# Decoder layers: gated recurrence, several attention kinds, and seven-product feed-forward networks

A Trainium2 kernel in Tile, and a series of changes to it. Each change is traced through the code, then its result is given.

The kernel keeps the residual stream transposed in `xT` and runs projections, attention and feed-forward layers over 512 tokens. The fp32 operands of the projections and the feed-forward matmuls are split into a high and a low `F32R` part, `mm3` forms three products per tile on PE, and the feed-forward matmuls use a seven-product block scheme in `gemm7`. A `Weaver` advances an estimated PE time and interleaves delayed generators, so the code order follows that clock. `manual_schedule` fixes the PE order to the code order, while Activation, DVE, Pool and the DMAs are placed by the scheduler, which also inserts the semaphores. The `Gemm` weights pass through two `raw` slots and four `wh`/`wl` slots, and PSUM through eight `b` banks.

## The inputs

The reference program's inputs, by name, type and shape:

~~~text
x: float32 [1, 512, 1024]
norm_mix: float32 [1, 1024]
w_in: float32 [1, 1024, 3352]
q_norm: float32 [1, 64]
k_norm: float32 [1, 3, 64]
cmp_pos_k: float32 [1, 32, 64]
cmp_pos_v: float32 [1, 32, 64]
cmp_k_w1: float32 [1, 2048, 128]
cmp_k_w2: float32 [1, 128, 64]
cmp_v_w1: float32 [1, 2048, 128]
cmp_v_w2: float32 [1, 128, 64]
hgrn_lb_logits: float32 [2, 512]
hgrn_o_norm: float32 [1, 128]
w_out: float32 [1, 1024, 1024]
norm_ffn: float32 [1, 1024]
w_gate_up: float32 [1, 1024, 5632]
w_down: float32 [1, 2816, 1024]
positions_2: int32 [1, 512]
attn_norm_2: float32 [2, 1024]
ffn_norm_2: float32 [2, 1024]
w_gate_up_2: float32 [2, 1024, 5632]
w_down_2: float32 [2, 2816, 1024]
da_w_qkv_2: float32 [1, 1024, 3072]
da_q_norm_2: float32 [1, 2, 64]
da_k_norm_2: float32 [1, 2, 64]
da_lambda_2: float32 [1, 4, 64]
da_subln_2: float32 [1, 128]
da_w_o_2: float32 [1, 1024, 1024]
kv_norm_2: float32 [1024]
w_kv_2: float32 [1024, 512]
k_norm_2: float32 [64]
sw_w_q_2: float32 [1, 1024, 1024]
sw_q_norm_2: float32 [1, 64]
sw_sinks_2: float32 [1, 16]
sw_w_o_2: float32 [1, 1024, 1024]
~~~

## The kernel

This version passes the check below. Parts that the changes do not touch are left out, as marked.

~~~python
import heapq
import math
from contextlib import ExitStack
import numpy as np
import concourse.bass as bass
import concourse.tile as tile
from concourse import mybir
F32 = mybir.dt.float32
F32R = mybir.dt.float32r
I32 = mybir.dt.int32
U8 = mybir.dt.uint8
AF = mybir.ActivationFunctionType
ALU = mybir.AluOpType
AX = mybir.AxisListType
PSUM = bass.MemoryType.PSUM
P = 128
RAW = 2
SLOTS = 9
T7B = 1
LS = [2.0, 2.0]
LA = [3]
APART = [8]
TD = [3, 1]
LT = [6.0, 6.0]
KD = 1
AHEAD = 3
LO_POOL = [4]
PM_DA = 4
PM_N = 6
L1 = [2.0]
L2 = [1.3]
L3 = [5.5]
L4 = [3.5]
LK = [12.0]
LQ = [9.0]
LO = [5.6, 2.8]
LIMIT = [5, 3, 3]
RATIO = [0.65, 1.0, 2.0, 0.8]
T = 512
NB = T // P
D = 1024
DT = D // P
FF = 2816
FT = FF // P
NEG = -1e30
EPS = 1e-6
C_Q, C_KC, C_KS, C_GATE, C_HQ, C_HF, C_HI, C_HG = 0, 512, 768, 1280, 1304, 1816, 2328, 2840
def shape_constants():
# ... lines 49 to 69 left out
    f = np.concatenate([ident, causal, cmp_add, cmp_mul, swa, np.tile(inv[None], (P, 1))], 1)
    return {"c_f32": np.ascontiguousarray(f), "c_lev": np.ascontiguousarray(lev)}
class Weaver:
    def __init__(self):
        self.t = 0.0
        self.q = []
        self.n = 0
    def spawn(self, gen, delay=0.0):
        heapq.heappush(self.q, (self.t + delay, self.n, gen))
        self.n += 1
# ... lines 80 to 87 left out
    def due(self):
        while self.step():
            pass
    def idle(self):
        if self.q:
            self.t = max(self.t, self.q[0][0])
    def run(self, gen):
        for _ in gen:
            self.due()
    def until(self, cond):
        while not cond():
            if not self.step():
                assert self.q
                self.idle()
# ... lines 102 to 106 left out
        def wrap(g):
            yield from g
            live[0] -= 1
# ... lines 110 to 131 left out
    def flush(self):
        while self.q:
            if not self.step():
                self.idle()
def seq(*gens):
    for g in gens:
        yield from g
def emit(ctx, tc, I, out, stop=None):
    nc = tc.nc
    pe, act, dve, pool = nc.tensor, nc.scalar, nc.vector, nc.gpsimd
    W = Weaver()
    def opened(name, bufs=1, space=None, side="left"):
        if space is not None:
            return tc.tile_pool(name=name, bufs=bufs, reuse_waits="tile", space=space)
        return tc.tile_pool(name=name, bufs=bufs, reuse_waits="tile", side=side)
    cp = ctx.enter_context(opened("cp"))
    xp = ctx.enter_context(opened("xp"))
    wp = ctx.enter_context(opened("wp"))
    sm_ = ctx.enter_context(opened("small", 4))
    pp = ctx.enter_context(opened("pp", 8, PSUM))
    ctx.enter_context(tc.manual_schedule(engines={mybir.EngineType.PE}))
    def bank():
        return pp.tile([P, 512], F32, name="b", tag="b")
    def mmr(o, l, r, n, start, stop, **kw):
        W.t += max(0.109, n * 0.000423) if n >= 256 else 0.213
        return pe.matmul(o, l, r, start=start, stop=stop, **kw)
    def mmf(o, l, r, n, start=True, stop=True):
        W.t += max(0.215, n * 0.0017)
        return pe.matmul(o, l, r, start=start, stop=stop)
    def tr(o, i):
        W.t += 0.109
        k = i.shape[0]
        return pe.transpose(o, i, ident[:k, :k])
    def mm3(o, a, b, n, first, last, **kw):
        (ah, al), (bh, bl) = a, b
        mmr(o, ah, bh, n, first, False, **kw)
        mmr(o, ah, bl, n, False, False, **kw)
        mmr(o, al, bh, n, False, last, **kw)
    pieces, subs = [], []
    state = {"dma": 0, "split": 0, "lo": 0}
    parts = {}
    OPERANDS = ("A11", "A12", "S1", "A22", "S2", "S4", "S3")
    LATE = (0, 2, 1, 3)
    class Gemm:
        def __init__(s, w, segs, kts, kind):
            s.N = sum(n for _, n in segs)
            s.w, s.segs, s.kts, s.kind = w, segs, kts, kind
            N, n = s.N, len(kts)
            s.groups = []
            if kind == "s":
                pieces.append((s, 0, n))
                first = len(subs)
                for o in OPERANDS:
                    subs.append((len(pieces) - 1, o, n // 2 * P))
                s.groups = [first + i for i in range(7)]
                return
            kpp = 2048 // N if N in (256, 512) else 4
            spp = max(1, 512 // N)
            for p0 in range(0, n, kpp):
                k = min(kpp, n - p0)
                pieces.append((s, p0, k))
                for s0 in range(0, k, 2):
                    g = []
                    for s1 in range(s0, min(k, s0 + 2), spp):
                        sk = min(spp, k - s1)
                        subs.append((len(pieces) - 1, s1 * N, sk * N))
                        g.append((len(subs) - 1, sk))
                    s.groups.append((p0 + s0, g))
    def load(i):
        g, p0, k = pieces[i]
        N = g.N
        raw = wp.tile([P, 2048], F32, name="raw", tag="raw", bufs=RAW)
# ... lines 204 to 210 left out
    def operand(pi, name):
# ... lines 212 to 214 left out
        if name == "A11":
            t_ = wp.tile([P, 512], F32, name="S1", tag="S1", bufs=1)
            parts["S1", pi] = t_[:, :k // 2 * P].rearrange("p (a m) -> p a m", m=P)
            pool.tensor_add(parts["S1", pi], a21, a22)
            pool.tensor_sub(a21, a11, a21)
        if name == "A12":
            pool.tensor_sub(a11, parts["S1", pi], a11)
        if name == "S1":
            pool.tensor_sub(a12, a12, a11)
        return {"A11": a11, "A12": a12, "S2": a11, "S1": parts["S1", pi], "S3": a21, "S4": a12, "A22": a22}[name]
    def need(i, base):
        while state["split"] <= min(base + AHEAD, len(subs) - 1):
            j = state["split"]
            pi, o, n = subs[j]
            while state["dma"] <= min(pi + RAW - 1, len(pieces) - 1):
                load(state["dma"])
                state["dma"] += 1
            h = wp.tile([P, 512], F32R, name="wh", tag="wh", bufs=AHEAD + 1)
            l = wp.tile([P, 512], F32R, name="wl", tag="wl", bufs=AHEAD + 1)
            hv, lv = h[:, :n], l[:, :n]
            if isinstance(o, str):
                src = operand(pi, o)
                hv, lv = (t_.rearrange("p (a m) -> p a m", m=P) for t_ in (hv, lv))
                eng = dve
            else:
                src = parts["raw", pi][:, o:o + n]
                state["lo"] += 1
                eng = pool if state["lo"] % LO_POOL[0] == 0 else dve
            act.activation(hv, src, AF.Copy)
            eng.tensor_sub(lv, src, hv.bitcast(F32))
            parts[j] = (h, l)
            state["split"] += 1
        return parts[i]
    def gemm(g, xs, evac, apart=False):
        N, n = g.N, len(g.kts)
        def done(j, b):
            r = evac(j, b)
            if r is not None:
                W.spawn(r, 0.0)
        if g.kind == "w":
            nj = N // P
            ps = [bank() for _ in range(nj)]
            if apart:
                grp = [x for _, gr in g.groups for x in gr]
                for j in range(nj):
                    k0 = 0
                    for si, sk in grp:
                        h, l = need(si, grp[0][0])
                        for s in range(sk):
                            sl = slice(s * N + j * P, s * N + (j + 1) * P)
                            mm3(ps[j], (h[:, sl], l[:, sl]), xs(k0 + s), T, k0 + s == 0, k0 + s == n - 1)
                        k0 += sk
                        if k0 == n:
                            done(j, ps[j])
                        yield 0
                return
            for p0, grp in g.groups:
                k0 = p0
                for si, sk in grp:
                    h, l = need(si, si)
                    for j in range(nj):
                        for s in range(sk):
                            sl = slice(s * N + j * P, s * N + (j + 1) * P)
                            mm3(ps[j], (h[:, sl], l[:, sl]), xs(k0 + s), T, k0 + s == 0, k0 + s == n - 1)
                        if k0 + sk == n:
                            done(j, ps[j])
                        yield 0
                    k0 += sk
        else:
            ps = [bank() for _ in range(NB)]
            for p0, grp in g.groups:
                ws = []
                for si, sk in grp:
                    h, l = need(si, grp[0][0])
                    ws += [(h[:, s * N:(s + 1) * N], l[:, s * N:(s + 1) * N]) for s in range(sk)]
                for tb in range(NB):
                    for s, w_ in enumerate(ws):
                        xh_, xl_ = xs(p0 + s)
                        tsl = slice(tb * P, (tb + 1) * P)
                        mm3(ps[tb][:, :N], (xh_[:, tsl], xl_[:, tsl]), w_, N, p0 + s == 0, p0 + s == n - 1)
                    if p0 + len(ws) == n:
                        done(tb, ps[tb])
                    yield 0
    def gemm7(g, xs, evac, late=False):
        X, Y, Z, V = (bank() for _ in range(4))
        nj = len(g.kts) // 2
        plan = ((X, "B11", True, "p1"), (Y, "B21", True, "c11"), (Z, "T1", True, "p5"), (V, "T4", True, "p4"),
                (X, "T2", False, "u2"), (Z, "B22", False, "c12"), (X, "T3", False, "u3"))
        def product(i, a0, a1):
            b, opn, first, event = plan[i]
            h, l = need(g.groups[i], g.groups[0] if late and i < 4 else g.groups[i])
            for a in range(a0, a1):
                sl = slice(a * P, (a + 1) * P)
                mm3(b[:, :256], (h[:, sl], l[:, sl]), xs(opn, a), 256, first and a == 0, a == nj - 1,
                    skip_group_check=True)
            if a1 == nj:
                evac(event, b[:, :256])
        steps = [(i, 0, nj) for i in range(7)]
        if late:
            steps = [(i, a0, a1) for a0, a1 in ((0, LA[0]), *((a, a + 1) for a in range(LA[0], nj))) for i in LATE]
            steps += [(i, 0, nj) for i in range(7) if i not in LATE]
        for i, a0, a1 in steps:
            product(i, a0, a1)
            yield 0
    w_in, w_out = I["w_in"][0], I["w_out"][0]
    k8 = list(range(DT))
    G = {}
    G["kc1"] = Gemm(w_in, [(C_KC, 256), (C_GATE, 24)], k8, "x")
# ... lines 323 to 329 left out
    def two_parts(name, w):
        for part in range(2):
            for d0 in range(0, DT, 2):
                G[name, part, d0] = Gemm(w, [(d0 * P, 256)], list(range(4 * part, 4 * part + 4)), "w")
    CH = ((0, 2), (2, 5), (5, 8), (8, 11))
    def ffn_order():
        for ci, (p0, p1) in enumerate(CH):
            for p_ in range(p0, p1):
                yield "g", p_
                if p_ == p0 and ci:
                    yield "d", ci - 1
                yield "u", p_
        yield "d", len(CH) - 1
    def ffn_plan(name, gu, dn):
        for what, i in ffn_order():
            if what == "d":
                for d0 in range(0, DT, 2):
                    G[name, "d", i, d0] = Gemm(dn, [(d0 * P, 256)], list(range(2 * CH[i][0], 2 * CH[i][1])), "s")
            else:
                G[name, what, i] = Gemm(gu, [((FF if what == "u" else 0) + i * 256, 256)], k8, "s")
# ... lines 350 to 364 left out
    def push(name):
        st = ExitStack()
        rights.append(st)
        return st.enter_context(opened(name, side="right"))
    def pop():
        rights.pop().close()
    inp = push("in1")
    xinp = push("xin")
    xt = [xinp.tile([P, D], F32, name=f"xt{b}") for b in range(NB)]
    cf = cp.tile([P, 128 + 512 + 128 + 128 + 256 + 32], F32, name="cf")
# ... lines 375 to 383 left out
    ones = cp.tile([P, 1], F32, name="ones")
    dve.memset(ones, 1.0)
    mhalf = cp.tile([P, 64], F32, name="mhalf")
    dve.memset(mhalf, -0.5)
    prow = xinp.tile([P, P], F32, name="prow")
    dve.memset(prow, 0.0)
    PR = {}
# ... lines 391 to 406 left out
    pT = cp.tile([P, P], F32, name="pT")
    def pcol(name, k=0, n=1):
        return pT[:, PR[name] + k:PR[name] + k + n]
    def bcast(ap, n):
        return bass.AP(tensor=ap.tensor, offset=ap.offset, ap=[[0, P], [1, n]])
    def rms_pow(o, ss, mul, n, eps=EPS):
        t_ = sm_.tile([P, n], F32, name="rp", tag=f"rp{n}")
        dve.tensor_scalar(t_, ss, mul, eps, op0=ALU.mult, op1=ALU.add)
        pool.tensor_tensor(o, t_, mhalf[:, :n], op=ALU.pow)
    class Act:
        def __init__(s, pl, bufs=4):
            s.pl, s.bufs = pl, bufs
            s.t = [None, None]
        def half(s, i):
            if s.t[i] is None:
                s.t[i] = [s.pl.tile([P, DT // 2, T], F32R, name="ah", tag="a", bufs=s.bufs) for _ in range(2)]
            return s.t[i]
        def part(s, k, n=1):
            h, l = s.half(k // 4)
            k %= 4
            return h[:, k:k + n], l[:, k:k + n]
        def __call__(s, k):
            h, l = s.half(k // 4)
            return h[:, k % 4], l[:, k % 4]
    class Act7:
        SLOT = {"B11": 0, "B21": 1, "B22": 2, "T1": 3, "T2": 4, "T3": 5, "T4": 6}
        def __init__(s, pl, n, tmp):
            s.h, s.l = (pl.tile([P, n, 7 * 256], F32R, name="o7", tag="o7" + x, bufs=1) for x in "hl")
            s.tmp = tmp
        def build(s, a, e, o, eng, delay=0.0):
            t_ = s.tmp.tile([P, 4, 256], F32, name="T7", tag="T7", bufs=T7B)
            b11, b12, b21, b22 = e[:, 0:256], e[:, 256:512], o[:, 0:256], o[:, 256:512]
            def put(sl, src):
                act.activation(s.h[:, a, sl], src, AF.Copy)
                dve.tensor_sub(s.l[:, a, sl], src, s.h[:, a, sl].bitcast(F32))
            put(slice(0, 256), b11)
            put(slice(256, 768), o)
            eng.tensor_sub(t_[:, 0], b12, b11)
            eng.tensor_sub(t_[:, 1], b22, t_[:, 0])
            eng.tensor_sub(t_[:, 2], b22, b12)
            eng.tensor_sub(t_[:, 3], b21, t_[:, 1])
            def sums():
                yield delay
                put(slice(768, 1792), t_.rearrange("p a t -> p (a t)"))
            if delay:
                W.spawn(sums())
            else:
                for _ in sums():
                    pass
        def __call__(s, name, a):
            sl = slice(s.SLOT[name] * 256, s.SLOT[name] * 256 + 256)
            return s.h[:, a, sl], s.l[:, a, sl]
    def split_act(a, d, src, gain):
        h, l = a(d)
        act.activation(h, src, AF.Copy, scale=gain)
        dve.scalar_tensor_tensor(l, src, gain, h.bitcast(F32), op0=ALU.mult, op1=ALU.subtract)
    xT = xp.tile([P, DT, T], F32, name="xT")
    class Norm:
        def __init__(s, ops, gains, tmp, seven=False):
            s.a, s.g, s.tmp, s.seven = ops, gains, tmp, seven
            s.rc = s.R = s.acc = None
            s.squares = 0
        def tile(s, d):
            if s.seven:
                t_ = s.tmp.tile([P, T], F32, name="ge", tag="ge", bufs=2)
                act.activation(t_, xT[:, d], AF.Copy, scale=s.g[0][:, d:d + 1])
                if d % 2 == 0:
                    s.e = t_
                else:
                    s.a[0].build(d // 2, s.e, t_, *((dve,) if d >= TD[0] else (pool, LT[0])))
            else:
                for a, g in zip(s.a, s.g):
                    split_act(a, d, xT[:, d], g[:, d:d + 1])
            if s.seven:
                W.spawn(s.square(d), LS[0] if d < DT - 1 else LS[1])
            else:
                for _ in s.square(d):
                    pass
        def square(s, d):
            if d == 0:
                s.acc = s.tmp.tile([P, T], F32, name="acc", tag="acc", bufs=1)
                act.activation(s.acc, xT[:, d], AF.Square)
            else:
                sq = s.tmp.tile([P, T], F32, name="sq", tag="sq", bufs=1)
                act.activation(sq, xT[:, d], AF.Square)
                (dve if d >= (TD[1] if s.seven else 6) else pool).tensor_add(s.acc, s.acc, sq)
            s.squares += 1
            return
            yield
        def finish(s):
            while s.squares < DT:
                yield 0.3
            yield 3.0
            ps = bank()
            for b in range(NB):
                mmf(ps[:, b:b + 1], s.acc[:, b * P:(b + 1) * P], ones, 1)
            rc = xp.tile([P, NB], F32, name="rc", tag="rc", bufs=2)
            rms_pow(rc, ps[:, :NB], 1.0 / D, NB)
            s.rc = rc
            if s.seven:
                yield 2.0
                s.spread(s.tmp)
        def spread(s, pl):
            ps = bank()
            for b in range(NB):
                mmf(ps[:, b * P:(b + 1) * P], s.rc[:, b:b + 1].to_broadcast([P, P]), ident, P)
            R = pl.tile([P, T], F32, name="R", tag="R", bufs=1)
            act.activation(R, ps, AF.Copy)
            s.R = R
        def ready(s):
            W.until(lambda: s.rc is not None and (s.R is not None or not s.seven))
    def residual(d0, nm):
        def f(j, ps):
            d = d0 + j
            dve.tensor_add(xT[:, d], xT[:, d], ps)
            if nm is not None:
                nm.tile(d)
        return f
    def residual7(d0, nm):
        e, o = xT[:, d0], xT[:, d0 + 1]
        half = {"p1": e[:, :256], "c11": e[:, :256], "p5": o[:, 256:], "u2": e[:, 256:], "p4": o[:, :256],
                "c12": e[:, 256:]}
        def f(event, ps):
            if event == "u3":
                ov = o.rearrange("p (l t) -> p l t", l=2)
                dve.tensor_add(ov, ov, ps[:, None, :].to_broadcast([P, 2, 256]))
            else:
                dve.tensor_add(half[event], half[event], ps)
            if nm is not None and event in ("c12", "u3"):
                nm.tile(d0 + (event == "u3"))
        return f
    def out_proj(name, xs, part, nm=None):
        for d0 in range(0, DT, 2):
            yield from gemm(G[name, part, d0], lambda k: xs(4 * part + k), residual(d0, nm), apart=(nm is not None and d0 >= APART[0]))
    def dump(stage):
        if stop != stage:
            return False
        W.flush()
        while rights:
            pop()
        for d in range(DT):
            nc.sync.dma_start(out[d * P:(d + 1) * P, :], xT[:, d])
        return True
    ev_turn = [0]
    def evac_copy(dst, src):
        ev_turn[0] += 1
        if ev_turn[0] % 2:
            act.activation(dst, src, AF.Copy)
        else:
            dve.tensor_copy(dst, src)
    ss0 = xp.tile([P, NB], F32, name="ss0")
# ... lines 558 to 571 left out
    for b in range(NB):
        junk = xinp.tile([P, D], F32, name="junk", tag="junk", bufs=1)
        act.activation(junk, xt[b], AF.Square, accum_out=ss0[:, b:b + 1])
    nm.rc = xp.tile([P, NB], F32, name="rc", tag="rc", bufs=2)
    rms_pow(nm.rc, ss0, 1.0 / D, NB)
    gqk = cp.tile([P, 3], F32, name="gqk")
    dve.tensor_scalar(gqk, pcol("k_norm", 0, 3), pcol("q_norm"), None, op0=ALU.mult)
    lba = cp.tile([P, 4], F32, name="lba")
    lbb = cp.tile([P, 4], F32, name="lbb")
    lt = cp.tile([P, 4], F32, name="lt")
# ... lines 582 to 585 left out
    og25 = cp.tile([P, 1], F32, name="og25")
    dve.tensor_scalar(og25, pcol("hgrn_o_norm"), 0.25, None, op0=ALU.mult)
    sub8 = cp.tile([P, 1], F32, name="sub8")
    dve.tensor_scalar(sub8, pcol("da_subln_2"), 0.8, None, op0=ALU.mult)
    cosT = cp.tile([P, NB, 32], F32, name="cosT")
    sinT = cp.tile([P, NB, 32], F32, name="sinT")
    posi = cp.tile([P, NB], I32, name="posi")
    pa = I["positions_2"]
    nc.scalar.dma_start(posi, bass.AP(tensor=pa.tensor, offset=pa.offset, ap=[[1, P], [P, NB]]))
    posf = cp.tile([P, NB], F32, name="posf")
    pool.tensor_copy(posf, posi)
    ang, kk, tmpr = (xinp.tile([P, NB, 32], F32, name=n_) for n_ in ("ang", "kk", "tmpr"))
    pool.tensor_mul(ang, posf[:, :, None].to_broadcast([P, NB, 32]), invf[:, None, :].to_broadcast([P, NB, 32]))
    MAGIC = 12582912.0
# ... lines 600 to 612 left out
    def stack_q(Qt, tpv):
        v = Qt.rearrange("p (a b) t -> p a b t", b=2)
        ev, od = v[:, :, 0, :], v[:, :, 1, :]
        act.activation(ev[0:64], tpv[0:64], AF.Copy)
        dve.tensor_sub(ev[64:128], tpv[0:64], ev[0:64].bitcast(F32))
        act.activation(od[64:128], tpv[64:128], AF.Copy)
        dve.tensor_sub(od[0:64], tpv[64:128], od[64:128].bitcast(F32))
    def scores(q, kh, kl, c0, n):
        ps = bank()
        mmr(ps[:, :n], q, kh[:, c0:c0 + n], n, True, False)
        mmr(ps[:, :n], q, kl[:, c0:c0 + n], n, False, True)
        return ps
    def masked_max(dst, ps, mask, mx):
        dve.tensor_tensor_reduce(out=dst, in0=ps, in1=mask, scale=1.0, scalar=-3e38,
                                 op0=ALU.add, op1=ALU.max, accum_out=mx)
    def transposed(pl, src, nb, bufs=3):
        tp = bank()
        for b in range(nb):
            tr(tp[:, b * P:(b + 1) * P], src[:, b * P:(b + 1) * P])
        pt = pl.tile([P, 512], F32, name="PT", tag="PT", bufs=bufs)
        evac_copy(pt[:, :nb * P], tp[:, :nb * P])
        return pt
    A = nm.a[0]
    ms = ExitStack()
    slots = ms.enter_context(opened("slots"))
    def slot(shape, name, dtype=F32):
        return slots.tile(shape, dtype, name=name, tag="a", bufs=SLOTS)
    mix = Act(slots, SLOTS)
    with ExitStack() as ns:
        npool = ns.enter_context(opened("np"))
        def first_R():
            yield 20.0
            nm.spread(npool)
        W.spawn(first_R())
        vtok = npool.tile([P, NB, 2, 2, 64], F32, name="vtok")
        KS, KHL = {}, []
        Q, QQ = [None] * NB, []
        lev = cp.tile([P, 8, P], U8, name="lev")
        def load_levels():
            levf = slot([P, 1024], "levf")
            nc.sync.dma_start(levf, I["c_lev"])
            yield 8.0
            pool.tensor_copy(lev.rearrange("p l n -> p (l n)"), levf)
        sq = npool.tile([P, NB, 8], F32, name="sq")
        nsq = npool.tile([P, NB, 8], F32, name="nsq")
        gates = npool.tile([P, NB, 8, 3], F32, name="gates")
        KC = npool.tile([P, 2, 32], F32, name="KC")
        VC = [npool.tile([P, 4, 64], F32, name=f"VC{g}") for g in range(2)]
        with ExitStack() as gs:
# ... lines 662 to 664 left out
            XX = [XXt[:, kv] for kv in range(2)]
            def ev_c(tb, ps):
                ct = gc_.tile([P, 4, 2, 64], F32, name="ct", tag="ct", bufs=2)
                act.activation(ct, ps[:, :256].rearrange("p (a d) -> p a d", a=4)[:, :, None, :]
                               .to_broadcast([P, 4, 2, 64]), AF.Copy, scale=nm.rc[:, tb:tb + 1])
                gt = sm_.tile([P, 24], F32, name="gt", tag="gt")
                hr = sm_.tile([P, 1], F32, name="hr", tag="hr")
# ... lines 672 to 689 left out
            def compress(kv, w1, w2):
# ... lines 691 to 693 left out
                w2t = gc_.tile([P, 64], F32, name="w2t", tag="w2t", bufs=2)
# ... lines 695 to 710 left out
                bia = sm_.tile([P, 1], F32, name="bia", tag="bia")
                dve.tensor_copy(bia, hps[:, 62:63])
                y = gc_.tile([P, 2, 32], F32, name="y", tag="cy", bufs=2)
                y2 = gc_.tile([P, 2, 32], F32, name="y2", tag="cy2", bufs=2)
# ... lines 715 to 721 left out
                if kv == 0:
                    hid = gc_.tile([P, 2, 32], F32, name="hidk")
# ... lines 724 to 728 left out
                    ck = gc_.tile([P, 2, 64], F32, name="ck")
                    cq = gc_.tile([P, 2, 64], F32, name="cq")
                    css = sm_.tile([P, 2], F32, name="css", tag="css")
                    crs = sm_.tile([P, 2], F32, name="crs", tag="crs")
# ... lines 733 to 737 left out
                    ckd = gc_.tile([P, 2, 2, 64], F32, name="ckd")
# ... lines 739 to 745 left out
                else:
                    hid = gc_.tile([P, 2, 4, 32], F32, name="hidv")
# ... lines 748 to 761 left out
            ktok = gp.tile([P, NB, 2, 2, 64], F32, name="ktok")
            def ev_kv(tb, ps):
                pv = ps.rearrange("p (a b c) -> p a b c", a=2, b=2)
                kd_ = ktok[:, tb].rearrange("p a g d -> p a (g d)")
                vd_ = vtok[:, tb].rearrange("p a g d -> p a (g d)")
                act.activation(kd_, pv[:, :, 0, :], AF.Copy, scale=nm.rc[:, tb:tb + 1])
                dve.tensor_scalar(vd_, pv[:, :, 1, :], nm.rc[:, tb:tb + 1], None, op0=ALU.mult)
            W.run(gemm(G["kv1"], A, ev_kv))
            def k_chain():
                kss = gp.tile([P, NB * 4], F32, name="kss")
                krs = gp.tile([P, NB * 4], F32, name="krs")
                kflat = ktok.rearrange("p b a g d -> p (b a g) d")
                kdup = gp.tile([P, NB * 4, 2, 64], F32, name="kdup")
# ... lines 775 to 796 left out
            def ev_q(tb, ps):
                qt = gq_.tile([P, 8, 64], F32, name="qt", tag="qt", bufs=2)
                qs = gq_.tile([P, 8, 64], F32, name="qs", tag="qs", bufs=2)
                qss = sm_.tile([P, 8], F32, name="qss", tag="qss")
# ... lines 801 to 820 left out
        def ev_hi(tb, ps):
            act.activation(hv[:, tb], ps, AF.Copy, scale=nm.rc[:, tb:tb + 1])
        def ev_f(h0):
            def f(j, ps):
                h = h0 + j
                t_ = tpool.tile([P, T], F32, name="t1", tag="t1")
                dve.tensor_mul(t_, ps, nm.R)
                act.activation(t_, t_, AF.Tanh, scale=0.5)
                pool.tensor_scalar(fT[:, h], t_, lba[:, h:h + 1], lbb[:, h:h + 1], op0=ALU.mult, op1=ALU.add)
            return f
        def ev_hq(h0):
            def f(j, ps):
                h = h0 + j
                t_ = tpool.tile([P, T], F32, name="t1", tag="t1")
                u_ = tpool.tile([P, T], F32, name="t2", tag="t2", bufs=1)
                dve.tensor_mul(t_, ps, nm.R)
                act.activation(u_, t_, AF.Tanh, scale=0.5)
                dve.scalar_tensor_tensor(qT[:, h], u_, 1.0, t_, op0=ALU.add, op1=ALU.mult)
            return f
        def nsa_block(qb):
            N = P * (qb + 1)
# ... lines 842 to 844 left out
            sums = sm_.tile([P, 3, 8], F32, name="sums", tag="sums")
            def combine(br, ob):
                cf_ = sm_.tile([P, 8], F32, name="cf", tag="cf")
# ... lines 848 to 851 left out
                if not acc:
                    acc.append(tpool.tile([P, 8, 64], F32, name="oacc", tag="oacc", bufs=2))
                    dve.tensor_mul(acc[0], ov, cb)
                else:
                    t_ = tpool.tile([P, 8, 64], F32, name="otmp", tag="otmp", bufs=1)
# ... lines 857 to 859 left out
            def finish():
                yield 3.0
                tp = bank()
                af = acc[0].rearrange("p h d -> p (h d)")
                for a in range(4):
                    tr(tp[:, a * P:(a + 1) * P], af[:, a * P:(a + 1) * P])
                tv = tp.rearrange("p (a t) -> p a t", a=4)
                o = qb * P
                mh, ml = mix.part(0, 4)
                act.activation(mh[:, :, o:o + P], tv, AF.Copy)
                dve.tensor_sub(ml[:, :, o:o + P], tv, mh[:, :, o:o + P].bitcast(F32))
            def compressed():
# ... lines 872 to 877 left out
                pc = tpool.tile([P, 8, 32], F32, name="pc", tag="pc", bufs=2)
                c8 = [P, 8, 32]
                dve.tensor_tensor(pc, sv, cadd[:, qb, None, :].to_broadcast(c8), op=ALU.add)
                mx = sm_.tile([P, 8], F32, name="mxc", tag="mxc")
# ... lines 882 to 898 left out
            def unit(br, h):
# ... lines 900 to 902 left out
                pm = tpool.tile([P, T], F32, name="pm", tag="pm", bufs=PM_N)
                mx = sm_.tile([P, 1], F32, name="mx", tag="mx", bufs=10)
                masked_max(pm[:, :N], sp[:, :N], cmask[:, T - N:T], mx)
                nb = sm_.tile([P, 1], F32, name="nb", tag="nb", bufs=10)
# ... lines 907 to 923 left out
            L = [lambda br=br, h=h: unit(br, h) for br in (1, 2) for h in range(8)]
# ... lines 925 to 931 left out
    with ExitStack() as gs:
# ... lines 933 to 935 left out
        def ev_hg(tb, ps):
            t_ = gp.tile([P, 512], F32, name="t1", tag="t1", bufs=2)
            u_ = gp.tile([P, 512], F32, name="t2", tag="t2", bufs=2)
            dve.tensor_scalar(t_, ps, nm.rc[:, tb:tb + 1], None, op0=ALU.mult)
            act.activation(u_, t_, AF.Tanh, scale=0.5)
            dve.scalar_tensor_tensor(sg[:, tb], u_, 1.0, t_, op0=ALU.add, op1=ALU.mult)
            n_hg.append(tb)
        def hgrn_head(h):
            q, f = qT[:, h], fT[:, h]
            kz = gp.tile([P, T], F32, name="kz", tag="kz", bufs=2)
            dve.tensor_scalar(kz, f, -1.0, 1.0, op0=ALU.mult, op1=ALU.add)
            at = gp.tile([P, 10, P], F32, name="at", tag="at", bufs=3)
            pool.memset(at[:, 0:4], 0.0)
            def level(l):
                lp = bank()
                for b in range(NB):
                    sl = slice(b * P, (b + 1) * P)
                    mmf(lp[:, sl], kz[:, sl], q[:, sl], P)
                dve.copy_predicated(at[:, 0:4], lev[:, l, None, :].to_broadcast([P, NB, P]),
                                    lp.rearrange("p (b t) -> p b t", b=NB))
# ... lines 956 to 960 left out
            F = f
            hseg = 1
            while hseg < 256:
# ... lines 964 to 970 left out
                Fn = gp.tile([P, ns_], F32, name=f"F{hseg}", tag=f"F{hseg}", bufs=2)
                dve.tensor_mul(Fn, Fv[:, :, 0], Fv[:, :, 1])
                F = Fn
# ... lines 974 to 990 left out
            def ablock(s, t):
                if s == t:
                    return at[:, s]
                if s // 2 == t // 2:
                    return at[:, 4 + s // 2]
                return at[:, 6 + 2 * s + (t - 2)]
# ... lines 997 to 1001 left out
            oss = sm_.tile([P, 4], F32, name="oss", tag="oss")
            rr = sm_.tile([P, 4], F32, name="rr", tag="rr")
            junk = gp.tile([P, 512], F32, name="junk", tag="junk", bufs=2)
# ... lines 1005 to 1007 left out
            on = gp.tile([P, 512], F32, name="on", tag="on", bufs=2)
# ... lines 1009 to 1020 left out
    def ffn_norm(gain):
        pop()
        pl = push("fin")
        return Norm([Act7(pl, DT // 2, pl)], [gain], pl, True)
# ... lines 1025 to 1030 left out
    def ffn(name, nm, make_next):
        A = nm.a[0]
        nxt = None
        with ExitStack() as fs:
            hp = fs.enter_context(opened("hid"))
            fp = fs.enter_context(opened("ffn"))
            ctile = lambda: fp.tile([P, T], F32, name="c", tag="c", bufs=6)
            gate = [None, None]
            H = [None]
            def tiles(post):
                st = {}
                def f(event, ps):
                    if event in ("p1", "u2"):
                        st[event] = fp.tile([P, 256], F32, name="pc", tag="pc", bufs=4)
                        act.activation(st[event], ps, AF.Copy)
                    elif event == "c11":
                        st["c1"] = ctile()
                        dve.tensor_add(st["c1"][:, :256], ps, st["p1"])
                    elif event == "c12":
                        dve.tensor_add(st["c1"][:, 256:], ps, st["u2"])
                        post(0, st["c1"])
                    elif event == "u3":
                        cv = st["c2"].rearrange("p (l t) -> p l t", l=2)
                        dve.tensor_add(cv, ps[:, None, :].to_broadcast([P, 2, 256]), cv)
                        post(1, st["c2"])
                    else:
                        if event == "p5":
                            st["c2"] = ctile()
                        act.activation(st["c2"][:, 256:] if event == "p5" else st["c2"][:, :256], ps, AF.Copy)
                return f
            def ev_g(j, c):
                nm.ready()
                dve.tensor_mul(c, c, nm.R)
                act.activation(c, c, AF.Silu)
                pool.tensor_mul(c, c, nm.R)
                gate[j] = c
            def ev_u(p_, last):
                u = []
                def f(j, c):
                    dve.tensor_mul(c, c, gate[j])
                    u.append(c)
                    if j:
                        H[0].build(p_, *u, *((dve,) if last else (pool, LT[1])))
                return f
            def to_tokens(d0):
                yield 2.0
                xo = fp.tile([P, NB, 256], F32, name="xo", tag="xo", bufs=2)
                for b0 in range(0, NB, 2):
                    ps = bank()
                    for b in range(2):
                        for j in range(2):
                            tr(ps[:, b * 256 + j * P:b * 256 + (j + 1) * P], xT[:, d0 + j, (b0 + b) * P:(b0 + b + 1) * P])
                    evac_copy(xo[:, b0:b0 + 2], ps.rearrange("p (b n) -> p b n", b=2))
                nc.sync.dma_start(out[:, d0 * P:(d0 + 2) * P].rearrange("(b p) n -> p b n", p=P), xo)
            for what, i in ffn_order():
                if what == "g":
                    W.run(gemm7(G[name, "g", i], A, tiles(ev_g), late=(i == 0)))
                elif what == "u":
                    ci = [c for c, (p0, p1) in enumerate(CH) if p0 <= i < p1][0]
                    if i == CH[ci][0]:
                        H[0] = Act7(hp, 3, fp)
                    W.run(gemm7(G[name, "u", i], A, tiles(ev_u(i - CH[ci][0], i == CH[-1][1] - 1))))
                else:
                    fin = i == len(CH) - 1
                    if fin:
                        pop()
                        if make_next:
                            nxt = make_next()
                    for d0 in range(0, DT, 2):
                        W.run(gemm7(G[name, "d", i, d0], H[0], residual7(d0, nxt)))
                        if fin and not make_next:
                            W.spawn(to_tokens(d0))
            if nxt is not None:
# ... lines 1104 to 1107 left out
    def da_norm():
        pl = push("dain")
        return Norm([Act(pl)], [pcol("attn_norm_2", 0, 8)], pl)
# ... lines 1111 to 1113 left out
    def rope_table(pl, name, gain, n):
        C = pl.tile([P, NB, n, 64], F32, name=name + "C")
        S = pl.tile([P, NB, n, 64], F32, name=name + "S")
# ... lines 1117 to 1127 left out
    def norm_rope(pl, ps, n, nv, C, S, tb, rcs):
        u = pl.tile([P, n, 64], F32, name="u", tag="u", bufs=2)
        act.activation(u.rearrange("p a d -> p (a d)"), ps, AF.Copy, scale=rcs)
        s2 = pl.tile([P, n, 64], F32, name="s2", tag="w_", bufs=1)
        ss = sm_.tile([P, n], F32, name="ssr", tag="ssr")
        act.activation(s2.rearrange("p a d -> p (a d)"), ps, AF.Square, scale=rcs)
        dve.tensor_reduce(ss, s2, AX.X, ALU.add)
        r_ = pl.tile([P, n, 64], F32, name="r_", tag="r_", bufs=2)
        w_ = pl.tile([P, n, 64], F32, name="w_", tag="w_", bufs=1)
# ... lines 1137 to 1151 left out
    def key_chain(pl, ps, nv, C, S, tb, rcs, K, done):
        r_, ss = norm_rope(pl, ps, 4, nv, C, S, tb, rcs)
        rk = sm_.tile([P, 4], F32, name="rk", tag="rk")
        rms_pow(rk, ss, 1.0 / 64, 4)
        kd = pl.tile([P, 4, 2, 64], F32, name="kd", tag="kd", bufs=KD)
# ... lines 1157 to 1168 left out
    def query_chain(pl, ps, nv, C, S, tb, rcs, Qs, sqs, qbufs):
        r_, ss = norm_rope(pl, ps, 4, nv, C, S, tb, rcs)
        s_ = pl.tile([P, 4], F32, name="sq", tag="sq", bufs=8)
        ns_ = pl.tile([P, 4], F32, name="nsq", tag="nsq", bufs=8)
# ... lines 1173 to 1180 left out
        Qt = pl.tile([P, 4, P], F32R, name="Q", tag="Q", bufs=qbufs)
        stack_q(Qt, tp[:, :256].rearrange("p (a t) -> p a t", a=2))
        Qs[tb] = Qt
    def da_layer(nm, gain):
        A = nm.a[0]
        outer = ExitStack()
        oT = Act(outer.enter_context(opened("oT")))
        with ExitStack() as ds:
            dp = ds.enter_context(opened("da"))
            nlam = dp.tile([P, 1], F32, name="nlam")
            with ExitStack() as gt:
                tp_ = gt.enter_context(opened("datmp"))
                gq = tp_.tile([P, 128], F32, name="gq")
                gk = tp_.tile([P, 128], F32, name="gk")
                lam4 = tp_.tile([P, 4, 64], F32, name="lam4")
# ... lines 1196 to 1198 left out
                CK, SK = rope_table(dp, "k", gk, 2)
                CQ, SQ = rope_table(dp, "q", gq, 2)
                lp = tp_.tile([P, 2, 64], F32, name="lp")
                ls = tp_.tile([P, 2], F32, name="ls")
# ... lines 1203 to 1211 left out
            def make(hg):
# ... lines 1213 to 1215 left out
                def ev_k(tb, ps):
                    nm.ready()
                    if g.K is None:
                        g.K = [dp.tile([P, 4, T], F32R, name="K", tag="K", bufs=4) for p_ in "hl"]
                    return key_chain(dp, ps[:, :256], 2, CK, SK, tb, nm.rc[:, tb:tb + 1], g.K, g.kd)
                def ev_q(tb, ps):
                    return query_chain(dp, ps[:, :256], 2, CQ, SQ, tb, nm.rc[:, tb:tb + 1], g.Q, g.s, 4)
                def ev_v(tb, ps):
                    if g.V is None:
                        g.V = dp.tile([P, NB, 256], F32, name="V", tag="V", bufs=2)
                    act.activation(g.V[:, tb], ps[:, :256], AF.Copy, scale=nm.rc[:, tb:tb + 1])
                    g.vd.append(tb)
# ... lines 1228 to 1230 left out
            def units(hg, g):
                def block(qb):
                    N = P * (qb + 1)
                    Nm = max(256, N)
                    st = {}
                    def unit(h):
# ... lines 1237 to 1239 left out
                        if h == 0:
                            st["sums"] = sm_.tile([P, 4], F32, name="dsum", tag="dsum")
                        sums = st["sums"]
                        pms = []
                        for c in range(2):
                            i = 2 * h + c
                            sp = scores(g.Q[qb][:, i], g.K[0][:, i], g.K[1][:, i], 0, Nm)
                            pm = dp.tile([P, T], F32, name="pm", tag="pm", bufs=PM_DA)
                            mx = sm_.tile([P, 1], F32, name="mx", tag="mx", bufs=10)
                            masked_max(pm[:, :N], sp[:, :N], cmask[:, T - N:T], mx)
                            nb = sm_.tile([P, 1], F32, name="nb", tag="nb", bufs=10)
# ... lines 1251 to 1256 left out
                        r1 = sm_.tile([P, 1], F32, name="r1", tag="r1")
                        ml = sm_.tile([P, 1], F32, name="ml", tag="ml")
# ... lines 1259 to 1275 left out
                        oss = sm_.tile([P, 2], F32, name="dss", tag="dss")
                        s0q = sm_.tile([P, 2], F32, name="s0q", tag="s0q")
                        rr = sm_.tile([P, 2], F32, name="drr", tag="drr")
                        on = dp.tile([P, 256], F32, name="on", tag="u", bufs=2)
# ... lines 1280 to 1286 left out
                        on2 = dp.tile([P, 2, P], F32, name="on2", tag="on2", bufs=2)
# ... lines 1288 to 1315 left out
    def swa_norm():
        qp = push("qin")
        pl = push("kvin")
        return Norm([Act(pl), Act(qp)], [pcol("kv_norm_2", 0, 8), pcol("attn_norm_2", 8, 8)], pl)
# ... lines 1320 to 1322 left out
    def swa_layer(nm, gain):
        outer = ExitStack()
        oT = Act(outer.enter_context(opened("oT")))
        with ExitStack() as ds:
            dp = ds.enter_context(opened("swa"))
            gq = dp.tile([P, 64], F32, name="gq")
            gk = dp.tile([P, 64], F32, name="gk")
            sink = dp.tile([P, 16], F32, name="sink")
# ... lines 1331 to 1333 left out
            CK, SK = rope_table(dp, "k", gk, 1)
            CQ, SQ = rope_table(dp, "q", gq, 1)
            ks = ExitStack()
            kp = ks.enter_context(opened("swk"))
            K = []
            V = dp.tile([P, NB, 4, 64], F32, name="V")
            kd = []
            def ev_kv(tb, ps):
                nm.ready()
                if not K:
                    K.extend(dp.tile([P, 4, T], F32R, name="K" + p_) for p_ in "hl")
                act.activation(V[:, tb].rearrange("p g d -> p (g d)"), ps[:, 256:512], AF.Copy,
                               scale=nm.rc[:, tb:tb + 1])
                return key_chain(kp, ps[:, :256], 1, CK, SK, tb, nm.rc[:, tb:tb + 1], K, kd)
            Qs = [[None] * NB for _ in range(4)]
            sqs = [[None] * NB for _ in range(4)]
            def q_gemm(hg):
                def ev_q(tb, ps):
                    return query_chain(dp, ps[:, :256], 1, CQ, SQ, tb, nm.rc[:, tb:tb + 1], Qs[hg], sqs[hg], 8)
                return gemm(G["sq", hg], nm.a[1], ev_q)
# ... lines 1354 to 1359 left out
            def units(hg):
                def block(qb):
                    c0 = max(0, qb - 1) * P
                    nk = 1 if qb == 0 else 2
                    N = nk * P
                    st = {}
                    def start():
# ... lines 1367 to 1369 left out
                        st["den"] = den = sm_.tile([P, 4], F32, name="den", tag="den")
                        st["es"] = es = sm_.tile([P, 4], F32, name="es", tag="es")
                        mx = sm_.tile([P, 4], F32, name="mx4", tag="mx4")
                        nb = sm_.tile([P, 4], F32, name="nb4", tag="nb4")
                        sk = sink[:, hg * 4:hg * 4 + 4]
                        pms = []
                        for h in range(4):
                            sp = scores(Qs[hg][qb][:, h], K[0][:, hg], K[1][:, hg], c0, 256)
                            pm = dp.tile([P, 256], F32, name="pm", tag="pm", bufs=4 * LIMIT[2])
# ... lines 1379 to 1406 left out
                        on = dp.tile([P, 4, 64], F32, name="on", tag="on", bufs=2)
# ... lines 1408 to 1437 left out
_INS = ['x', 'norm_mix', 'w_in', 'q_norm', 'k_norm', 'cmp_pos_k', 'cmp_pos_v', 'cmp_k_w1', 'cmp_k_w2', 'cmp_v_w1',
# ... lines 1439 to 1442 left out
def kernel(**inputs):
    import concourse.bacc as bacc
    from concourse.bass_utils import run_bass_kernel_spmd
    nc = bacc.Bacc("TRN2", target_bir_lowering=False, num_devices=1)
    arrays, aps = {}, {}
    for name in _INS:
# ... lines 1449 to 1451 left out
    for key, a in arrays.items():
        aps[key[3:-5]] = nc.dram_tensor(key, a.shape, mybir.dt.from_np(a.dtype), kind="ExternalInput").ap()
    out = nc.dram_tensor("out_0_dram", (T, D), F32, kind="ExternalOutput").ap()
    with tile.TileContext(nc, schedule_with_timeline_sim=True) as tc:
        with ExitStack() as ctx:
            emit(ctx, tc, aps, out)
    r = run_bass_kernel_spmd(nc, [arrays], core_ids=[0])
    return r.results[0]["out_0_dram"].reshape(1, T, D)
~~~

## The check

Each version is built for the chip and then run in the instruction-level simulator with its race detector on. The run must end, and the outputs must be finite and agree with the reference within bounds. A version can fail by a data race (a PSUM bank conflict among them), a semaphore race, a deadlock, NaN or inf, wrong values, a read of memory that it has not written, or a refusal by the build. The simulator fills memory that was never written with NaN and refuses most reads of bytes that still belong to an earlier tile. Tile gives a tile its slot at its first write; tiles of one tag take their slots in the order in which the code first writes them, while other ready work may be reordered; a deadlock over slots is found when the kernel is built.

## Change 1, to the kernel above

~~~diff
--- before.py
+++ after.py
@@ -537,7 +537,7 @@
         return f
     def out_proj(name, xs, part, nm=None):
         for d0 in range(0, DT, 2):
-            yield from gemm(G[name, part, d0], lambda k: xs(4 * part + k), residual(d0, nm), apart=(nm is not None and d0 >= APART[0]))
+            yield from gemm(G[name, part, d0], lambda k: xs(4 * part + k), residual(d0, nm))
     def dump(stage):
         if stop != stage:
             return False
@@ -1084,7 +1084,7 @@
                 nc.sync.dma_start(out[:, d0 * P:(d0 + 2) * P].rearrange("(b p) n -> p b n", p=P), xo)
             for what, i in ffn_order():
                 if what == "g":
-                    W.run(gemm7(G[name, "g", i], A, tiles(ev_g), late=(i == 0)))
+                    W.run(gemm7(G[name, "g", i], A, tiles(ev_g)))
                 elif what == "u":
                     ci = [c for c, (p0, p1) in enumerate(CH) if p0 <= i < p1][0]
                     if i == CH[ci][0]:
@@ -1452,7 +1452,7 @@
     for key, a in arrays.items():
         aps[key[3:-5]] = nc.dram_tensor(key, a.shape, mybir.dt.from_np(a.dtype), kind="ExternalInput").ap()
     out = nc.dram_tensor("out_0_dram", (T, D), F32, kind="ExternalOutput").ap()
-    with tile.TileContext(nc, schedule_with_timeline_sim=True) as tc:
+    with tile.TileContext(nc) as tc:
         with ExitStack() as ctx:
             emit(ctx, tc, aps, out)
     r = run_bass_kernel_spmd(nc, [arrays], core_ids=[0])
~~~

The change drops the `apart` argument in `out_proj` and the `late` argument of the gate `gemm7`, and builds `TileContext` without `schedule_with_timeline_sim`. Two things are to be checked: whether each `wh`/`wl` pair keeps its slot until the products that `gemm7` now issues in `plan` order have read it, and whether the default scheduler can free every single-slot tile such as `T7` beside the fixed PE order.

`need(i, base)` splits subs up to `base + AHEAD`, and the tags `wh` and `wl` have `AHEAD + 1` = 4 slots each. Without `late`, `product` runs for i = 0 to 6 and calls `need(g.groups[i], g.groups[i])`, so pairs i to i+3 are allocated, four in all. Pair i+3 takes the slot of pair i-1, whose matmuls stand earlier in the PE order and need nothing from pair i+3. Each pair therefore stays until its product has read it.

`T7` has one slot. `tile(1)` builds on `pool` with delay 6.0 and `tile(3)` on `dve`. The first tile is read by `put(slice(768, 1792), ...)`, an Activation and a DVE instruction that wait for Pool's subtractions and for no later matmul. Only PE is fixed, so the scheduler can place them before DVE's subtractions for d = 3.

The `o7h` and `o7l` tiles in `hid` are single too. `ffn_order` yields `"d", ci - 1` before the next chunk's first `"u", p_`, so PE's reads of the old `H[0]` precede every matmul on the new one.

Verdict: it passes the check.

Result: the version passed the check.

## Change 2, to the kernel above

~~~diff
--- before.py
+++ after.py
@@ -29,13 +29,13 @@
 PM_N = 6
 L1 = [2.0]
 L2 = [1.3]
-L3 = [5.5]
-L4 = [3.5]
+L3 = [3.5]
+L4 = [2.8]
 LK = [12.0]
-LQ = [9.0]
-LO = [5.6, 2.8]
+LQ = [7.2]
+LO = [5.6, 3.5]
 LIMIT = [5, 3, 3]
-RATIO = [0.65, 1.0, 2.0, 0.8]
+RATIO = [0.52, 1.0, 2.0, 0.8]
 T = 512
 NB = T // P
 D = 1024
@@ -149,7 +149,7 @@
     wp = ctx.enter_context(opened("wp"))
     sm_ = ctx.enter_context(opened("small", 4))
     pp = ctx.enter_context(opened("pp", 8, PSUM))
-    ctx.enter_context(tc.manual_schedule(engines={mybir.EngineType.PE}))
+    ctx.enter_context(tc.manual_schedule(engines={mybir.EngineType.PE, mybir.EngineType.Activation, mybir.EngineType.DVE, mybir.EngineType.Pool}))
     def bank():
         return pp.tile([P, 512], F32, name="b", tag="b")
     def mmr(o, l, r, n, start, stop, **kw):
~~~

The change puts Activation, DVE and Pool under `manual_schedule` beside PE, and alters the weaving constants `L3`, `L4`, `LQ`, `LO` and `RATIO`. Two things are to be checked: whether the `pm` tiles under the new delays are reused only after readers issued earlier, and whether the delayed `sums` of one `build` is issued before the next `build` on `dve` writes the single `T7` slot.

Where the lines are printed, `masked_max` writes `pm` on DVE, and the slot counts `PM_N` = 6, `PM_DA` = 4 and `4 * LIMIT[2]` = 12 are untouched by the diff. No `pm` tile takes part in the circle below.

With `TD[0]` = 3, `tile(1)` calls `build` with `pool` and a delay of 6.0, and `tile(3)` with `dve`. Between them stands the `gemm` of `d0` = 2: 2 × 4 × 3 matmuls, each adding 512 × 0.000423 = 0.217 to `W.t`, 5.2 in all. Since 5.2 is under 6.0, the `put(slice(768, 1792), ...)` of d = 1 is issued after `eng.tensor_sub(t_[:, 0], b12, b11)` of d = 3.

DVE now keeps that order, and the Trainium skill's PSUM page calls the VectorE queue strict FIFO. The subtraction of d = 3 needs the one `T7` slot; the tile of d = 1 holds it until the `dve.tensor_sub` in its `put` has read it; that read stands behind the waiting subtraction. The later weight splits stall too, so both `raw` slots stay held and the next load waits. The build deadlocks.

Verdict: it deadlocks.

Result: the version deadlocked.

~~~text
DeadlockException: Deadlock detected!
Tile raw_3734 (needed by I-3735, InstDMACopy from kernel.py::208) is waiting for a slot of tag 'raw' (without tag= or offset=, a tile's tag is its name) of pool 'wp' (bufs=2); all of that tag's slots are held by raw_3617, raw_3673.
Tile T7_3697 (needed by I-3702, InstTensorTensor from kernel.py::444) is waiting for a slot of tag 'T7' (without tag= or offset=, a tile's tag is its name) of pool 'fin' (bufs=1); all of that tag's slots are held by T7_3641.
If the tiles on a line above must be live at the same time, raise bufs= for their tag or give some of them another tag.
  line 1455, in kernel: with tile.TileContext(nc, schedule_with_timeline_sim=True) as tc:
~~~

## Change 3, on top of change 1

~~~diff
--- before.py
+++ after.py
@@ -17,10 +17,6 @@
 RAW = 2
 SLOTS = 9
 T7B = 1
-LS = [2.0, 2.0]
-LA = [3]
-APART = [8]
-TD = [3, 1]
 LT = [6.0, 6.0]
 KD = 1
 AHEAD = 3
@@ -245,7 +241,7 @@
             parts[j] = (h, l)
             state["split"] += 1
         return parts[i]
-    def gemm(g, xs, evac, apart=False):
+    def gemm(g, xs, evac):
         N, n = g.N, len(g.kts)
         def done(j, b):
             r = evac(j, b)
@@ -254,20 +250,6 @@
         if g.kind == "w":
             nj = N // P
             ps = [bank() for _ in range(nj)]
-            if apart:
-                grp = [x for _, gr in g.groups for x in gr]
-                for j in range(nj):
-                    k0 = 0
-                    for si, sk in grp:
-                        h, l = need(si, grp[0][0])
-                        for s in range(sk):
-                            sl = slice(s * N + j * P, s * N + (j + 1) * P)
-                            mm3(ps[j], (h[:, sl], l[:, sl]), xs(k0 + s), T, k0 + s == 0, k0 + s == n - 1)
-                        k0 += sk
-                        if k0 == n:
-                            done(j, ps[j])
-                        yield 0
-                return
             for p0, grp in g.groups:
                 k0 = p0
                 for si, sk in grp:
@@ -295,26 +277,18 @@
                     if p0 + len(ws) == n:
                         done(tb, ps[tb])
                     yield 0
-    def gemm7(g, xs, evac, late=False):
+    def gemm7(g, xs, evac):
         X, Y, Z, V = (bank() for _ in range(4))
         nj = len(g.kts) // 2
-        plan = ((X, "B11", True, "p1"), (Y, "B21", True, "c11"), (Z, "T1", True, "p5"), (V, "T4", True, "p4"),
-                (X, "T2", False, "u2"), (Z, "B22", False, "c12"), (X, "T3", False, "u3"))
-        def product(i, a0, a1):
-            b, opn, first, event = plan[i]
-            h, l = need(g.groups[i], g.groups[0] if late and i < 4 else g.groups[i])
-            for a in range(a0, a1):
+        plan = ((X, "B11", True, "p1"), (Y, "B21", True, "c11"), (Z, "T1", True, "p5"), (X, "T2", False, "u2"),
+                (V, "T4", True, "p4"), (Z, "B22", False, "c12"), (X, "T3", False, "u3"))
+        for si, (b, opn, first, event) in zip(g.groups, plan):
+            h, l = need(si, si)
+            for a in range(nj):
                 sl = slice(a * P, (a + 1) * P)
                 mm3(b[:, :256], (h[:, sl], l[:, sl]), xs(opn, a), 256, first and a == 0, a == nj - 1,
                     skip_group_check=True)
-            if a1 == nj:
-                evac(event, b[:, :256])
-        steps = [(i, 0, nj) for i in range(7)]
-        if late:
-            steps = [(i, a0, a1) for a0, a1 in ((0, LA[0]), *((a, a + 1) for a in range(LA[0], nj))) for i in LATE]
-            steps += [(i, 0, nj) for i in range(7) if i not in LATE]
-        for i, a0, a1 in steps:
-            product(i, a0, a1)
+            evac(event, b[:, :256])
             yield 0
     w_in, w_out = I["w_in"][0], I["w_out"][0]
     k8 = list(range(DT))
@@ -465,7 +439,6 @@
         def __init__(s, ops, gains, tmp, seven=False):
             s.a, s.g, s.tmp, s.seven = ops, gains, tmp, seven
             s.rc = s.R = s.acc = None
-            s.squares = 0
         def tile(s, d):
             if s.seven:
                 t_ = s.tmp.tile([P, T], F32, name="ge", tag="ge", bufs=2)
@@ -473,29 +446,18 @@
                 if d % 2 == 0:
                     s.e = t_
                 else:
-                    s.a[0].build(d // 2, s.e, t_, *((dve,) if d >= TD[0] else (pool, LT[0])))
+                    s.a[0].build(d // 2, s.e, t_, *((dve,) if d == DT - 1 else (pool, LT[0])))
             else:
                 for a, g in zip(s.a, s.g):
                     split_act(a, d, xT[:, d], g[:, d:d + 1])
-            if s.seven:
-                W.spawn(s.square(d), LS[0] if d < DT - 1 else LS[1])
-            else:
-                for _ in s.square(d):
-                    pass
-        def square(s, d):
             if d == 0:
                 s.acc = s.tmp.tile([P, T], F32, name="acc", tag="acc", bufs=1)
                 act.activation(s.acc, xT[:, d], AF.Square)
             else:
                 sq = s.tmp.tile([P, T], F32, name="sq", tag="sq", bufs=1)
                 act.activation(sq, xT[:, d], AF.Square)
-                (dve if d >= (TD[1] if s.seven else 6) else pool).tensor_add(s.acc, s.acc, sq)
-            s.squares += 1
-            return
-            yield
+                (dve if d >= 6 else pool).tensor_add(s.acc, s.acc, sq)
         def finish(s):
-            while s.squares < DT:
-                yield 0.3
             yield 3.0
             ps = bank()
             for b in range(NB):
~~~

The change removes the `apart` and `late` paths, runs the squares inside `Norm.tile`, and reorders `plan` in `gemm7` so that `T2` precedes `T4`. Two things are to be checked: whether `finish` reads `s.acc` only after all `DT` squares have been added, and whether each entry of `plan` meets its own weight operand through `g.groups`, in the order of `OPERANDS`.

`Norm.tile` now issues the `AF.Square` and the `tensor_add` into `s.acc` itself, so no square is left pending in the weaver once `tile(7)` has returned. `finish`, provided that the lines left out spawn it after `tile(7)`, yields 3.0 before its `mmf` reads `s.acc`, and the tracked dependency on that tile places the read after the eight contributions. This place then holds.

`OPERANDS` is still `("A11", "A12", "S1", "A22", "S2", "S4", "S3")`, and `zip(g.groups, plan)` pairs by position. Position 3 of `plan` is now `(X, "T2", False, "u2")` and meets `A22`; position 4 is `(V, "T4", True, "p4")` and meets `S2`. In the version it starts from, position 3 paired `A22` with `T4` and position 4 paired `S2` with `T2`.

`operand` forms S2 = A21 + A22 - A11, so the two operands are different matrices. Bank X now accumulates A22·T2, and V holds S2·T4. In `residual7`, `e[:, 256:]` takes `u2`, `o[:, :256]` takes `p4` and `u3`, and `o[:, 256:]` takes `u3`. Three of the four quarters of each product are wrong numbers.

Verdict: it gives wrong values.

Result: the version gave wrong values.

~~~text
output 0 (1, 512, 1024): relative error 4.837e+00 (under 2e-2 is asked for); farthest at (0, 235, 1006): 872.2744750976562 for -30.92487335205078
~~~

## Change 4, on top of change 1

~~~diff
--- before.py
+++ after.py
@@ -17,10 +17,6 @@
 RAW = 2
 SLOTS = 9
 T7B = 1
-LS = [2.0, 2.0]
-LA = [3]
-APART = [8]
-TD = [3, 1]
 LT = [6.0, 6.0]
 KD = 1
 AHEAD = 3
@@ -29,13 +25,13 @@
 PM_N = 6
 L1 = [2.0]
 L2 = [1.3]
-L3 = [5.5]
-L4 = [3.5]
+L3 = [3.5]
+L4 = [2.8]
 LK = [12.0]
-LQ = [9.0]
-LO = [5.6, 2.8]
+LQ = [7.2]
+LO = [5.6, 3.5]
 LIMIT = [5, 3, 3]
-RATIO = [0.65, 1.0, 2.0, 0.8]
+RATIO = [0.52, 1.0, 2.0, 0.8]
 T = 512
 NB = T // P
 D = 1024
@@ -170,8 +166,7 @@
     pieces, subs = [], []
     state = {"dma": 0, "split": 0, "lo": 0}
     parts = {}
-    OPERANDS = ("A11", "A12", "S1", "A22", "S2", "S4", "S3")
-    LATE = (0, 2, 1, 3)
+    OPERANDS = ("A11", "A12", "S1", "S2", "A22", "S4", "S3")
     class Gemm:
         def __init__(s, w, segs, kts, kind):
             s.N = sum(n for _, n in segs)
@@ -245,7 +240,7 @@
             parts[j] = (h, l)
             state["split"] += 1
         return parts[i]
-    def gemm(g, xs, evac, apart=False):
+    def gemm(g, xs, evac):
         N, n = g.N, len(g.kts)
         def done(j, b):
             r = evac(j, b)
@@ -254,20 +249,6 @@
         if g.kind == "w":
             nj = N // P
             ps = [bank() for _ in range(nj)]
-            if apart:
-                grp = [x for _, gr in g.groups for x in gr]
-                for j in range(nj):
-                    k0 = 0
-                    for si, sk in grp:
-                        h, l = need(si, grp[0][0])
-                        for s in range(sk):
-                            sl = slice(s * N + j * P, s * N + (j + 1) * P)
-                            mm3(ps[j], (h[:, sl], l[:, sl]), xs(k0 + s), T, k0 + s == 0, k0 + s == n - 1)
-                        k0 += sk
-                        if k0 == n:
-                            done(j, ps[j])
-                        yield 0
-                return
             for p0, grp in g.groups:
                 k0 = p0
                 for si, sk in grp:
@@ -295,26 +276,18 @@
                     if p0 + len(ws) == n:
                         done(tb, ps[tb])
                     yield 0
-    def gemm7(g, xs, evac, late=False):
+    def gemm7(g, xs, evac):
         X, Y, Z, V = (bank() for _ in range(4))
         nj = len(g.kts) // 2
-        plan = ((X, "B11", True, "p1"), (Y, "B21", True, "c11"), (Z, "T1", True, "p5"), (V, "T4", True, "p4"),
-                (X, "T2", False, "u2"), (Z, "B22", False, "c12"), (X, "T3", False, "u3"))
-        def product(i, a0, a1):
-            b, opn, first, event = plan[i]
-            h, l = need(g.groups[i], g.groups[0] if late and i < 4 else g.groups[i])
-            for a in range(a0, a1):
+        plan = ((X, "B11", True, "p1"), (Y, "B21", True, "c11"), (Z, "T1", True, "p5"), (X, "T2", False, "u2"),
+                (V, "T4", True, "p4"), (Z, "B22", False, "c12"), (X, "T3", False, "u3"))
+        for si, (b, opn, first, event) in zip(g.groups, plan):
+            h, l = need(si, si)
+            for a in range(nj):
                 sl = slice(a * P, (a + 1) * P)
                 mm3(b[:, :256], (h[:, sl], l[:, sl]), xs(opn, a), 256, first and a == 0, a == nj - 1,
                     skip_group_check=True)
-            if a1 == nj:
-                evac(event, b[:, :256])
-        steps = [(i, 0, nj) for i in range(7)]
-        if late:
-            steps = [(i, a0, a1) for a0, a1 in ((0, LA[0]), *((a, a + 1) for a in range(LA[0], nj))) for i in LATE]
-            steps += [(i, 0, nj) for i in range(7) if i not in LATE]
-        for i, a0, a1 in steps:
-            product(i, a0, a1)
+            evac(event, b[:, :256])
             yield 0
     w_in, w_out = I["w_in"][0], I["w_out"][0]
     k8 = list(range(DT))
@@ -465,7 +438,6 @@
         def __init__(s, ops, gains, tmp, seven=False):
             s.a, s.g, s.tmp, s.seven = ops, gains, tmp, seven
             s.rc = s.R = s.acc = None
-            s.squares = 0
         def tile(s, d):
             if s.seven:
                 t_ = s.tmp.tile([P, T], F32, name="ge", tag="ge", bufs=2)
@@ -473,29 +445,18 @@
                 if d % 2 == 0:
                     s.e = t_
                 else:
-                    s.a[0].build(d // 2, s.e, t_, *((dve,) if d >= TD[0] else (pool, LT[0])))
+                    s.a[0].build(d // 2, s.e, t_, *((dve,) if d == DT - 1 else (pool, LT[0])))
             else:
                 for a, g in zip(s.a, s.g):
                     split_act(a, d, xT[:, d], g[:, d:d + 1])
-            if s.seven:
-                W.spawn(s.square(d), LS[0] if d < DT - 1 else LS[1])
-            else:
-                for _ in s.square(d):
-                    pass
-        def square(s, d):
             if d == 0:
                 s.acc = s.tmp.tile([P, T], F32, name="acc", tag="acc", bufs=1)
                 act.activation(s.acc, xT[:, d], AF.Square)
             else:
                 sq = s.tmp.tile([P, T], F32, name="sq", tag="sq", bufs=1)
                 act.activation(sq, xT[:, d], AF.Square)
-                (dve if d >= (TD[1] if s.seven else 6) else pool).tensor_add(s.acc, s.acc, sq)
-            s.squares += 1
-            return
-            yield
+                (dve if d >= 6 else pool).tensor_add(s.acc, s.acc, sq)
         def finish(s):
-            while s.squares < DT:
-                yield 0.3
             yield 3.0
             ps = bank()
             for b in range(NB):
~~~

The change removes the `apart` and `late` paths, runs the squares inside `Norm.tile`, reorders `OPERANDS` and `plan`, and alters weaving delays. Two things are to be checked: whether `OPERANDS` and `plan` pair each product with its operand after the in-place updates in `operand`, and whether the `dve` `build` at `d == DT - 1` can get the `T7` slot while an earlier `sums` is pending.

`operand` forms S1 in its own tile and turns `a21` into S3 at `"A11"`. It turns `a11` into S2 = S1 - A11 at `"A12"`, after the split of A11 was issued, and `a12` into S4 = A12 - S2 at `"S1"`, after the split of A12. Position 3 is then `"S2"`, the updated `a11`, and `plan` gives it `T2`; position 4 is `"A22"`, never overwritten, and gets `T4`. The last two are S4 with `B22` and S3 with `T3`. Tracked dependencies hold each overwrite behind the earlier reads, so all seven pairs match.

`tile(5)` builds on `pool` with delay 6.0 and `tile(7)` on `dve`, one `gemm` of 24 × 0.217 = 5.2 later, so the `put` of d = 5 is issued after DVE's subtractions of d = 7. That `put` needs only Pool's four finished subtractions and writes `s.h` and `s.l`. `manual_schedule` names PE alone, so the scheduler can place its Activation and DVE instructions first, which frees the `T7` slot for d = 7.

Verdict: it passes the check.

Result: the version passed the check.

## Change 5, on top of change 4

~~~diff
--- before.py
+++ after.py
@@ -17,6 +17,10 @@
 RAW = 2
 SLOTS = 9
 T7B = 1
+LS = [2.0, 2.0]
+LA = [3]
+APART = [8]
+TD = [3, 1]
 LT = [6.0, 6.0]
 KD = 1
 AHEAD = 3
@@ -25,13 +29,13 @@
 PM_N = 6
 L1 = [2.0]
 L2 = [1.3]
-L3 = [3.5]
-L4 = [2.8]
+L3 = [5.5]
+L4 = [3.5]
 LK = [12.0]
-LQ = [7.2]
-LO = [5.6, 3.5]
+LQ = [9.0]
+LO = [5.6, 2.8]
 LIMIT = [5, 3, 3]
-RATIO = [0.52, 1.0, 2.0, 0.8]
+RATIO = [0.65, 1.0, 2.0, 0.8]
 T = 512
 NB = T // P
 D = 1024
@@ -145,7 +149,7 @@
     wp = ctx.enter_context(opened("wp"))
     sm_ = ctx.enter_context(opened("small", 4))
     pp = ctx.enter_context(opened("pp", 8, PSUM))
-    ctx.enter_context(tc.manual_schedule(engines={mybir.EngineType.PE}))
+    ctx.enter_context(tc.manual_schedule(engines={mybir.EngineType.PE, mybir.EngineType.Activation, mybir.EngineType.DVE, mybir.EngineType.Pool}))
     def bank():
         return pp.tile([P, 512], F32, name="b", tag="b")
     def mmr(o, l, r, n, start, stop, **kw):
~~~

The change restores the earlier weaving constants, defines `LS`, `LA`, `APART` and `TD` again, and puts Activation, DVE and Pool under `manual_schedule`. Two things are to be checked: whether the `dve` `build` at `d == DT - 1` is issued after the delayed `sums` that reads the previous `T7` tile, and whether each Activation write of the single `sq` slot follows an add that Pool can reach.

`Norm.tile` builds d = 1, 3 and 5 with `(pool, LT[0])` and d = 7 with `(dve,)`. From d = 5 to d = 7 `out_proj` runs one `gemm`: 2 × 4 × 3 matmuls of 0.217, or 5.2 on `W.t`. `sums` of d = 5 yields 6.0, so its `put` is issued after the four `eng.tensor_sub` of d = 7.

DVE now runs in code order, and the Trainium skill's PSUM page calls its queue strict FIFO. The first subtraction of d = 7 waits for the single `T7` slot; the tile of d = 5 holds it until the `dve.tensor_sub` of its `put` reads it; that instruction is queued behind the waiter. The circle is closed. DVE's weight splits behind it free no `raw` slot, so the next load waits as well.

The `sq` slot is no part of it. Pool's add of d = 3 stands behind subtractions that wait for `sums` of d = 1, due 0.8 later, while Activation's next `sq` write, at d = 4, comes 3.9 later. The adds of d = 6 and 7 are on DVE.

Verdict: it deadlocks.

Result: the version deadlocked.

~~~text
DeadlockException: Deadlock detected!
Tile raw_3929 (needed by I-3930, InstDMACopy from kernel.py::207) is waiting for a slot of tag 'raw' (without tag= or offset=, a tile's tag is its name) of pool 'wp' (bufs=2); all of that tag's slots are held by raw_3673, raw_3732.
Tile T7_3821 (needed by I-3826, InstTensorTensor from kernel.py::421) is waiting for a slot of tag 'T7' (without tag= or offset=, a tile's tag is its name) of pool 'fin' (bufs=1); all of that tag's slots are held by T7_3762.
If the tiles on a line above must be live at the same time, raise bufs= for their tag or give some of them another tag.
  line 1420, in kernel: with tile.TileContext(nc) as tc:
~~~
